# Attention group: order of the next unit's score matmuls relative to the query-stack wait on the tensor engine

A Trainium2 kernel in raw Bass, reviewed for correctness before it was run.

## The reference

~~~python
import jax, jax.numpy as jnp
from jax import lax
import numpy as np
D_MODEL = 1024
BATCH = 1
SEQ = 512
DEPTH = 2
DEC_BATCH = 1
DEC_SEQ = 256
PAST_LEN = 128
GRID_W = 64
EPS = 1e-6
GLA_HEADS = 4
GLA_KEY_DIM = D_MODEL // 2
GLA_VALUE_DIM = D_MODEL
GLA_DK = GLA_KEY_DIM // GLA_HEADS
GLA_DV = GLA_VALUE_DIM // GLA_HEADS
GATE_RANK = 16
GATE_NORMALIZER = 16.0
GLA_CHUNK = 64
ATT_HEAD_DIM = 64
ATT_Q_HEADS = D_MODEL // ATT_HEAD_DIM
ATT_KV_HEADS = 4
ATT_GROUP = ATT_Q_HEADS // ATT_KV_HEADS
ATT_Q_DIM = ATT_Q_HEADS * ATT_HEAD_DIM
ATT_KV_DIM = ATT_KV_HEADS * ATT_HEAD_DIM
ROPE_AXIS_DIM = ATT_HEAD_DIM // 2
ROPE_THETA = 10000.0
Q_BLOCK = 128
IN_SIZES = (GLA_KEY_DIM, GLA_KEY_DIM, GLA_VALUE_DIM, GATE_RANK, GATE_RANK, GLA_VALUE_DIM,
            ATT_Q_DIM, ATT_KV_DIM, ATT_KV_DIM, ATT_Q_DIM, D_MODEL, D_MODEL)
IN_DIM = sum(IN_SIZES)
kernel_name = 'hybrid_gla_axial_gqa_encoder'
def rmsnorm(x, g):
    xf = x.astype(jnp.float32)
    y = xf * lax.rsqrt(jnp.mean(xf * xf, axis=-1, keepdims=True) + EPS)
    return (y * g.astype(jnp.float32)).astype(x.dtype)
def split_points():
    pts, acc = [], 0
    for s in IN_SIZES[:-1]:
        acc += s
        pts.append(acc)
    return pts
def gla_scan(q, k, v, g, strict):
    B, H, T, dk = q.shape
    dv = v.shape[-1]
    n = T // GLA_CHUNK
    def to_chunks(a):
        return jnp.moveaxis(a.reshape(B, H, n, GLA_CHUNK, a.shape[-1]), 2, 0)
    idx = jnp.arange(GLA_CHUNK)
    mask = (idx[:, None] > idx[None, :]) if strict else (idx[:, None] >= idx[None, :])
    def step(S, inp):
        qi, ki, vi, gi = inp
        b = jnp.cumsum(gi, axis=2)
        diff = b[:, :, :, None, :] - b[:, :, None, :, :]
        decay = jnp.exp(jnp.where(mask[None, None, :, :, None], diff, -jnp.inf))
        A = jnp.einsum('bhic,bhjc,bhijc->bhij', qi, ki, decay)
        o = (jnp.einsum('bhij,bhjv->bhiv', A, vi)
             + jnp.einsum('bhic,bhcv->bhiv', qi * jnp.exp(b), S))
        b_last = b[:, :, -1:, :]
        S = (jnp.exp(b_last[:, :, 0, :])[..., None] * S
             + jnp.einsum('bhjc,bhjv->bhcv', ki * jnp.exp(b_last - b), vi))
        return S, o
    S0 = jnp.zeros((B, H, dk, dv), jnp.float32)
    _, o = lax.scan(step, S0, (to_chunks(q), to_chunks(k), to_chunks(v), to_chunks(g)))
    return jnp.moveaxis(o, 0, 2).reshape(B, H, T, dv)
def gla_branch(qa, ka, va, gfl, gbl, za, w_gate_f, b_gate_f, w_gate_b, b_gate_b,
               gla_norm_g, w_branch_a):
    B, T, _ = qa.shape
    def heads(a, d):
        return a.reshape(B, T, GLA_HEADS, d).transpose(0, 2, 1, 3).astype(jnp.float32)
    q = heads(qa, GLA_DK) * (GLA_DK ** -0.5)
    k = heads(ka, GLA_DK)
    v = heads(va, GLA_DV)
    gf = heads(jax.nn.log_sigmoid((gfl @ w_gate_f + b_gate_f).astype(jnp.float32)) / GATE_NORMALIZER, GLA_DK)
    gb = heads(jax.nn.log_sigmoid((gbl @ w_gate_b + b_gate_b).astype(jnp.float32)) / GATE_NORMALIZER, GLA_DK)
    flip = lambda a: jnp.flip(a, axis=2)
    o_f = gla_scan(q, k, v, gf, False)
    o_b = flip(gla_scan(flip(q), flip(k), flip(v), flip(gb), True))
    o = (o_f + o_b).transpose(0, 2, 1, 3)
    o = rmsnorm(o, gla_norm_g).reshape(B, T, GLA_VALUE_DIM).astype(za.dtype)
    return (o * jax.nn.silu(za)) @ w_branch_a
def axial_rope_angles(T):
    rows = T // GRID_W
    r = jnp.repeat(jnp.arange(rows, dtype=jnp.float32), GRID_W)
    c = jnp.tile(jnp.arange(GRID_W, dtype=jnp.float32), rows)
    nf = ROPE_AXIS_DIM // 2
    inv = ROPE_THETA ** (-jnp.arange(nf, dtype=jnp.float32) / nf)
    return r[:, None] * inv, c[:, None] * inv
def rotate(xs, ang):
    half = xs.shape[-1] // 2
    cos = jnp.cos(ang)[None, :, None, :]
    sin = jnp.sin(ang)[None, :, None, :]
    x1, x2 = xs[..., :half], xs[..., half:]
    return jnp.concatenate([x1 * cos - x2 * sin, x2 * cos + x1 * sin], axis=-1)
def apply_axial_rope(x, ang_r, ang_c):
    xf = x.astype(jnp.float32)
    out = jnp.concatenate([rotate(xf[..., :ROPE_AXIS_DIM], ang_r),
                           rotate(xf[..., ROPE_AXIS_DIM:], ang_c)], axis=-1)
    return out.astype(x.dtype)
def block_attention(q, k, v):
    B, T, _, dh = q.shape
    nb = T // Q_BLOCK
    qb = jnp.moveaxis(q.reshape(B, nb, Q_BLOCK, ATT_KV_HEADS, ATT_GROUP, dh), 1, 0)
    scale = ATT_HEAD_DIM ** -0.5
    def one(qblk):
        s = jnp.einsum('bqkgd,bskd->bkgqs', qblk, k).astype(jnp.float32) * scale
        p = jax.nn.softmax(s, axis=-1)
        return jnp.einsum('bkgqs,bskd->bqkgd', p.astype(v.dtype), v)
    o = lax.map(one, qb)
    return jnp.moveaxis(o, 0, 1).reshape(B, T, ATT_Q_DIM)
def attn_branch(qb, kb, vb, zb, q_norm_g, k_norm_g, w_branch_b):
    B, T, _ = qb.shape
    q = rmsnorm(qb.reshape(B, T, ATT_Q_HEADS, ATT_HEAD_DIM), q_norm_g)
    k = rmsnorm(kb.reshape(B, T, ATT_KV_HEADS, ATT_HEAD_DIM), k_norm_g)
    v = vb.reshape(B, T, ATT_KV_HEADS, ATT_HEAD_DIM)
    ang_r, ang_c = axial_rope_angles(T)
    q = apply_axial_rope(q, ang_r, ang_c)
    k = apply_axial_rope(k, ang_r, ang_c)
    o = block_attention(q, k, v)
    return (o * jax.nn.silu(zb)) @ w_branch_b
def layer(x, norm_g, w_in, w_gate_f, b_gate_f, w_gate_b, b_gate_b, gla_norm_g,
          q_norm_g, k_norm_g, w_branch_a, w_branch_b, w_out):
    h = rmsnorm(x, norm_g)
    proj = h @ w_in
    qa, ka, va, gfl, gbl, za, qb, kb, vb, zb, ma, mb = jnp.split(proj, split_points(), axis=-1)
    ya = gla_branch(qa, ka, va, gfl, gbl, za, w_gate_f, b_gate_f, w_gate_b, b_gate_b,
                    gla_norm_g, w_branch_a)
    yb = attn_branch(qb, kb, vb, zb, q_norm_g, k_norm_g, w_branch_b)
    merged = jax.nn.sigmoid(ma) * ya + jax.nn.sigmoid(mb) * yb
    return x + merged @ w_out
def trunk(x, norm_g, w_in, w_gate_f, b_gate_f, w_gate_b, b_gate_b, gla_norm_g,
          q_norm_g, k_norm_g, w_branch_a, w_branch_b, w_out, final_norm_g):
    for l in range(DEPTH):
        x = layer(x, norm_g[l], w_in[l], w_gate_f[l], b_gate_f[l], w_gate_b[l], b_gate_b[l],
                  gla_norm_g[l], q_norm_g[l], k_norm_g[l], w_branch_a[l], w_branch_b[l], w_out[l])
    return rmsnorm(x, final_norm_g)
def setup_inputs(seed: int = 0) -> dict:
    key = jax.random.key(seed)
    ks = jax.random.split(key, 16)
    f32 = jnp.float32
    nrm = lambda k, shape, s: jax.random.normal(k, shape, f32) * s
    return {
        'x_prompt': nrm(ks[0], (BATCH, SEQ, D_MODEL), 1.0),
        'x_sample': nrm(ks[1], (DEC_BATCH, DEC_SEQ, D_MODEL), 1.0),
        'norm_g': 1.0 + nrm(ks[2], (DEPTH, D_MODEL), 0.02),
        'w_in': nrm(ks[3], (DEPTH, D_MODEL, IN_DIM), D_MODEL ** -0.5),
        'w_gate_f': nrm(ks[4], (DEPTH, GATE_RANK, GLA_KEY_DIM), GATE_RANK ** -0.5),
        'b_gate_f': nrm(ks[5], (DEPTH, GLA_KEY_DIM), 0.1),
        'w_gate_b': nrm(ks[6], (DEPTH, GATE_RANK, GLA_KEY_DIM), GATE_RANK ** -0.5),
        'b_gate_b': nrm(ks[7], (DEPTH, GLA_KEY_DIM), 0.1),
        'gla_norm_g': 1.0 + nrm(ks[8], (DEPTH, GLA_DV), 0.02),
        'q_norm_g': 1.0 + nrm(ks[9], (DEPTH, ATT_HEAD_DIM), 0.02),
        'k_norm_g': 1.0 + nrm(ks[10], (DEPTH, ATT_HEAD_DIM), 0.02),
        'w_branch_a': nrm(ks[11], (DEPTH, GLA_VALUE_DIM, D_MODEL), GLA_VALUE_DIM ** -0.5),
        'w_branch_b': nrm(ks[12], (DEPTH, ATT_Q_DIM, D_MODEL), ATT_Q_DIM ** -0.5),
        'w_out': nrm(ks[13], (DEPTH, D_MODEL, D_MODEL), D_MODEL ** -0.5),
        'final_norm_g': 1.0 + nrm(ks[14], (D_MODEL,), 0.02),
    }
def reference(x_prompt, x_sample, norm_g, w_in, w_gate_f, b_gate_f, w_gate_b, b_gate_b,
              gla_norm_g, q_norm_g, k_norm_g, w_branch_a, w_branch_b, w_out, final_norm_g):
    y_prompt = trunk(x_prompt, norm_g, w_in, w_gate_f, b_gate_f, w_gate_b, b_gate_b, gla_norm_g,
                     q_norm_g, k_norm_g, w_branch_a, w_branch_b, w_out, final_norm_g)
    y_sample = trunk(x_sample, norm_g, w_in, w_gate_f, b_gate_f, w_gate_b, b_gate_b, gla_norm_g,
                     q_norm_g, k_norm_g, w_branch_a, w_branch_b, w_out, final_norm_g)
    return (y_prompt, y_sample)
_drawn_inputs = setup_inputs
def setup_inputs(seed=0):
    import zlib
    import numpy as np
    out = dict(_drawn_inputs(seed))
    spreads = {}
    factors = {'norm_g': 2.878,
     'b_gate_f': 3.768,
     'b_gate_b': 4.066,
     'gla_norm_g': 6.425,
     'q_norm_g': 8.0,
     'k_norm_g': 8.0,
     'final_norm_g': 2.877}
    for name, (base, spread) in spreads.items():
        noise = np.random.default_rng([zlib.crc32(name.encode()), seed]).standard_normal(out[name].shape)
        drawn = base * np.exp(spread * noise) if base else spread * noise
        out[name] = __import__('jax').numpy.asarray(drawn.astype(out[name].dtype))
    for name, factor in factors.items():
        out[name] = (out[name] * factor).astype(out[name].dtype)
    return out
~~~

## The kernel before

This version passed the check below.

Parts that the change does not touch are left out, as marked.

~~~python
from contextlib import contextmanager
import numpy as np
import concourse.bass as bass
from concourse import mybir
F32 = mybir.dt.float32
F32R = mybir.dt.float32r
U8 = mybir.dt.uint8
ALU = mybir.AluOpType
ACT = mybir.ActivationFunctionType
AX = mybir.AxisListType
P = 128
D = 1024
KT = D // P
SEQS = (512, 256)
TOK = sum(SEQS)
NT = TOK // P
NTP = SEQS[0] // P
NH = NT // 2
DEPTH = 2
EPS = 1e-6
HALF = 512
FH = TOK // 2
GH, GK, GV = 4, 128, 256
RANK = 16
GR = 2 * RANK
GATE_NORM = 16.0
LEVELS = (1, 2, 4, 8, 16, 32, 64, 128, 256)
NMASK = 7
CHUNK = 64
QUARTER = 32
AH, KVH, DH = 16, 4, 64
GROUP = AH // KVH
GRID_W, ROPE_THETA = 64, 10000.0
UNITS = NTP + 1
QK0_BANKS, GL_BANKS, QK1_FREE = ((6, 7, 0, 1), (2, 3, 6, 7)), (5, 4), (-5, -5, -3, -2, -2, -2, -1, 0)
OUT_BANKS = ((0, 1, 2, 3, 4, 5), (6, 7, 0, 1, 2, 3))
OUT_FREE = ((-5, -4, -3, -2, -1, 0), (None, None, -5, -4, -3, -2))
FIRST_BANKS = 4, 2, 4
H0_TURN, H1_TURN = 9, 4
Z_BANK, Z_AT = 6, (4, 2)
C_QKV, C_GATES, C_ZA, C_QB, C_ZB, C_MA, C_MB = 0, 2048, 2080, 3104, 4640, 5664, 6688
RING = 4
SKEW = 3
BGW = 256
BG_BANK = 5
J_Q, J_K, J_V, J_ZB, J_MA, J_MB, NBG = 0, 4, 5, 6, 10, 14, 18
BG_BLOCKS = 2 * KT
BG_TILES = BG_BLOCKS * NT
ROPE_GROUPS = 5
# ... lines 50 to 60 left out
GLA_FIRST = KT * NT
GLA_STEPS = len(LEVELS) + 1
GLA_GROUPS = 2 * GH + 1
GLA_TURN = GLA_FIRST + BG_TILES
GLA_DONE = spread(GLA_FIRST, GLA_STEPS, (1, GLA_FIRST + 4), (5, GLA_FIRST + KT * NT), (9, GLA_TURN - 6), (GLA_STEPS, GLA_TURN))
GATE_STEP = 3
ATT_FIRST, ATT_TAIL = (24, 6, 6, 6), 12
ATT_TILES = ((2, 2, 2, 7, 1, 2, 6, 2, 4, 3, 3, 6, 3, 3, 2, 2, 3, 2, 3, 2),) + 3 * (
    (4, 2, 2, 8, 2, 2, 6, 2, 6, 3, 3, 2, 4, 6, 3, 3, 6, 3, 6, 5),)
ATT_DONE = [[first + sum(tiles[:n + 1]) for n in range(GROUP * UNITS)] for first, tiles in zip(ATT_FIRST, ATT_TILES)]
ATT_DONE = [[u + (u % NT in (1, 5)) for u in done] for done in ATT_DONE]
ATT_PIECE = [done.index(KT * NT) for done in ATT_DONE]
for done, n in zip(ATT_DONE, ATT_PIECE):
    assert done[-1] == BG_TILES - ATT_TAIL and done[n - 1] == KT * NT - 2
Q_SLOT = 0, 1, 2, 0
Q_PARTS = [{3: (0, 1), 6: (2, 3), last: (4, 5)} for last in (11, 8, 8, 8)]
PAIR_END = (1, 3, 4)
ATT_START = [start_steps(0, first, done, BG_BLOCKS) for first, done in zip(ATT_FIRST, ATT_DONE)]
GLA_START = start_steps(GLA_FIRST // NT, GLA_FIRST, GLA_DONE, BG_BLOCKS)
BASE = 16512
R_X = BASE
R_ACT = R_X + NT * D * 4
R_W = R_ACT + 2 * KT * TOK * 4
R_V = R_W + 3 * RING * HALF * 4
R_M = R_V + NT * D * 4
R_O = R_M + NT * D * 4
R_G = R_O + 2 * KT * TOK * 4
R_S = R_G + NT * HALF * 4
ROW = TOK * 4
PER_TURN = {
# ... lines 91 to 123 left out
WRONG = {}
# ... lines 125 to 250 left out
def trunk(nc, x_prompt, x_sample, norm_g, w_in, w_gate_f, b_gate_f, w_gate_b, b_gate_b, gla_norm_g,
# ... lines 252 to 282 left out
    proj = nc.dram_tensor("proj", [P, NBG, NT, BGW], F32, kind="Internal")
# ... lines 284 to 314 left out
    R_T = R_O + 4 * ROW
    NSTAT = NT * (AH + KVH)
# ... lines 317 to 328 left out
    ps = nc.alloc_psum_tensor("ps", [P, 8 * HALF], F32)
# ... lines 330 to 346 left out
    def phase_end(eng, at, own, free=False):
        eng.drain().then_inc(own, 1)
        if own is s.pe_phase and free:
            for name in ("act_phase", "dve_phase", "pool_phase"):
                at.skip(name, 1)
            return
        if own is not s.pe_phase:
            eng.wait_ge(s.pe_phase, at("pe_phase"))
        if own is not s.act_phase:
            eng.wait_ge(s.act_phase, at("act_phase"))
        if own is not s.dve_phase:
            eng.wait_ge(s.dve_phase, at("dve_phase"))
        if own is not s.pool_phase:
            eng.wait_ge(s.pool_phase, at("pool_phase"))
        eng.sem_inc(s.passed, 1)
    with nc.Block() as block:
# ... lines 363 to 458 left out
        def _(pe):
# ... lines 460 to 522 left out
            def gemm_branch(m_hi, m_lo, turns=None, first=0, half_free=True, after=None, enter=None):
                pieces = [(c, piece) for c in range(4) for piece in range(2)]
                for k in range(KT):
                    pe.wait_ge(s.w_lo_done, at("w_lo_done"))
                    if k == KT // 2 and not half_free:
                        pe.wait_ge(s.turn_free, at.peek("turn_free", 2))
                    for c, piece in pieces:
# ... lines 530 to 540 left out
                        mm(out, w_hi[:, k % RING, col], m_hi(k, at0, n), start=(k == 0 and opens), stop=False, skip_group_check=True)
                        mm(out, w_hi[:, k % RING, col], m_lo(k, at0, n), start=False, stop=False, skip_group_check=True)
                        last = mm(out, w_lo[:, k % RING, col], m_hi(k, at0, n), start=False, stop=(k == KT - 1), skip_group_check=True)
                        if k == KT - 1 and (flat + n) % HALF == 0:
                            last.then_inc(s.gemm_ready, 1)
                        if turns and first <= k < first + 3 and piece == 1 and c % 2 == 1:
                            turns(2 * (k - first) + c // 2)
                    (last if k < KT - 1 else pe.drain()).then_inc(s.w_used, 1)
                    if after:
                        after(k)
                at.skip("drained", NT)
            def gemm_gates(half, b):
                pe.wait_ge(s.turn_free, at.peek("turn_free", 2))
                if half == 0:
                    pe.wait_ge(s.gate_w, at("gate_w"))
                tok = slice(half * FH, (half + 1) * FH)
                for k in range(KT):
                    mm(bank(b, FH), gw[:, k, :], act_hi[:, k, tok], start=(k == 0), stop=False)
                    last = mm(bank(b, FH), gw[:, k, :], act_lo[:, k, tok], start=False, stop=(k == KT - 1))
                last.then_inc(s.gemm_ready, 1)
                at.skip("drained", 1)
            def gemm_features_half(half, banks, behind, turns):
                tok = slice(half * FH, (half + 1) * FH)
                for k in range(KT):
                    pe.wait_ge(s.w_lo_done, at("w_lo_done"))
                    for c in range(4):
                        if k == 0:
                            pe.wait_ge(s.drained, at.peek("drained", c + 1 - behind))
                        col = slice(c * P, (c + 1) * P)
                        last = three_passes(bank(banks[c], FH), w_hi[:, k % RING, col], w_lo[:, k % RING, col],
                                            act_hi[:, k, tok], act_lo[:, k, tok], k == 0, k == KT - 1)
                        if k == KT - 1:
                            last.then_inc(s.gemm_ready, 1)
                    (last if k < KT - 1 else pe.drain()).then_inc(s.w_used, 1)
                    turns(k)
                at.skip("drained", 4)
            def gemm_output(first, banks, free, turns):
                for i in range(2 * KT):
                    k, c = divmod(i, 2)
                    pe.wait_ge(s.w_lo_done, at("w_lo_done"))
                    if first == 0 and k % (KT // 2) == 0 and c == 0:
                        pe.wait_ge(s.merged_lo, at("merged_lo", NT))
                    for n in range(NH):
                        b = banks[c * NH + n]
                        if k == 0 and free[c * NH + n] is not None:
                            pe.wait_ge(s.drained, at.peek("drained", free[c * NH + n]))
                        tok = slice((first + n) * P, (first + n + 1) * P)
                        last = three_passes(bank(b), o_hi[:, k, tok], o_lo[:, k, tok], w_hi[:, i % RING, :],
                                            w_lo[:, i % RING, :], k == 0, k == KT - 1)
                        if k == KT - 1:
                            last.then_inc(s.gemm_ready, 1)
                    (last if k < KT - 1 else pe.drain()).then_inc(s.w_used, 1)
                    turns(i)
                at.skip("drained", 2 * NH)
            def turn_normed(t, half, base, spare=0):
                if half == 0:
                    pe.wait_ge(s.hn_ready, at("hn_ready"))
                turn_step(hn[:, t % NH, half * HALF:(half + 1) * HALF], half, base, spare)
            def gemm_features():
                for k in range(KT):
                    pe.wait_ge(s.w_lo_done, at("w_lo_done"))
                    for b in range(8):
                        if k == 0:
                            pe.wait_ge(s.drained, at.peek("drained", QK1_FREE[b]))
                        col = slice(b // 2 * P, (b // 2 + 1) * P)
                        tok = slice(b % 2 * FH, (b % 2 + 1) * FH)
                        last = three_passes(bank(b, FH), w_hi[:, k % RING, col], w_lo[:, k % RING, col],
                                            act_hi[:, k, tok], act_lo[:, k, tok], k == 0, k == KT - 1)
                        if k == KT - 1:
                            last.then_inc(s.gemm_ready, 1)
                    (last if k < KT - 1 else pe.drain()).then_inc(s.w_used, 1)
                at.skip("drained", 8)
            def turn_step(src, m, base=6, spare=0):
                pe.wait_ge(s.turn_free, at.peek("turn_free", 1 - spare))
                at.skip("turn_free", 1)
                for j in range(4):
                    last = nc.tensor.transpose(ps[:, (base + m % 2) * HALF + j * P:(base + m % 2) * HALF + (j + 1) * P],
                                               src[:, j * P:(j + 1) * P], ident[:])
                last.then_inc(s.turned, 1)
            def half_of(src, half):
                return lambda t: turn_step(src[:, t, half * HALF:(half + 1) * HALF], t)
            def first_gates(d):
                if d == 0:
                    pe.wait_ge(s.gla_fix, at("gla_fix"))
                    pe.wait_ge(s.drained, at.peek("drained", 0))
                else:
                    pe.wait_ge(s.gate_used, at("gate_used"))
                for start, n in ((0, HALF), (HALF, TOK - HALF)):
                    z = Z_BANK * HALF + start
                    last = mm(ps[:, z:z + n], wg_fix[:, d, :], gl_t[:, start:start + n], start=True, stop=True)
                last.then_inc(s.gate_ready, 1)
            def gla_gates():
                pe.wait_ge(s.gla_fix, at("gla_fix"))
                pe.wait_ge(s.o_read, at("o_read"))
                for d, start, n in ((0, 0, HALF), (0, HALF, TOK - HALF), (1, 0, TOK - HALF), (1, TOK - HALF, HALF)):
                    z = 2 * HALF + d * TOK + start
                    last = mm(ps[:, z:z + n], wg_fix[:, d, :], gl_t[:, start:start + n], start=True, stop=True)
                last.then_inc(s.gate_ready, 1)
            def gla_levels(h, done, more):
                for n in range(GLA_STEPS):
                    pe.wait_ge(s.prod_free, at("prod_free"))
                    if n != 1:
                        pe.wait_ge(s.k_ready, at("k_ready"))
                    if n > 0:
                        pe.wait_ge(s.q_ready, at("q_ready"))
                    span = LEVELS[max(n - 1, 0)]
                    if span == 256:
                        for j in range(NTP):
                            i0, of = (2 * P, 0) if j < 2 else (0, 1)
                            last = mm(ps[:, j * 2 * P:(j + 1) * 2 * P], scaled[:, 4, j * P:(j + 1) * P],
                                      scaled[:, of, i0:i0 + 2 * P], start=True, stop=True)
                    elif span == 128:
                        for j in range(NT):
                            i = j ^ 1
                            last = mm(ps[:, j * P:(j + 1) * P], scaled[:, 4, j * P:(j + 1) * P],
                                      scaled[:, j % 2, i * P:(i + 1) * P], start=True, stop=True)
                    else:
                        chunk = QUARTER if span < QUARTER else CHUNK
                        for c in range(0, TOK, chunk):
                            to = c
                            if n == 0:
                                rhs = view(qk_t, h * (2 * TOK) + c, (1, chunk))
                            elif span == CHUNK:
                                to = c ^ CHUNK
                                rhs = scaled[:, c // CHUNK % 2, to:to + chunk]
                            else:
                                rhs = view(scaled, TOK + c, (2 * span, chunk // (2 * span)), (span - TOK, 2), (1, span))
                            last = mm(ps[c % P:c % P + chunk, to:to + chunk], scaled[:, 4, c:c + chunk], rhs, start=True, stop=True)
                    last.then_inc(s.prod, 1)
                    background(done[n - 1] if n else GLA_FIRST, done[n])
                    if more and n == GATE_STEP:
                        gla_gates()
            def gla_values(h):
                pe.wait_ge(s.a_ready, at("a_ready"))
                for i in range(NT):
                    out = ps[:, 2 * HALF + i * GV:2 * HALF + (i + 1) * GV]
                    terms = [(amat[:, i, :], i), (aoff1[:, i ^ 1, :], i ^ 1)]
                    if i < NTP:
                        terms += [(aoff2[:, j, i % 2, :], j) for j in ((2, 3) if i < 2 else (0, 1))]
                    for n, (a, j) in enumerate(terms):
                        last = mm(out, a, view(va, h * GV + j * D, (1, GV)), start=(n == 0), stop=(n == len(terms) - 1))
                last.then_inc(s.gla_o, 1)
            def turn_keys():
                pe.wait_ge(s.k_staged, at("k_staged"))
                for t in range(NT):
                    last = nc.tensor.transpose(ps[:, t * P:(t + 1) * P], view(k_st, t * P, (1, P)), ident[:])
                last.then_inc(s.k_turned, 1)
            def turn_queries(g, pair, tiles, b):
                for t in tiles:
                    col = g * (GROUP * DH) + pair * P
                    last = nc.tensor.transpose(ps[:, b * HALF + (t - tiles[0]) * P:b * HALF + (t - tiles[0] + 1) * P],
                                               q[:, t, col:col + P], ident[:])
                last.then_inc(s.q_turned, 1)
            def attention_group(g):
                def scores(n):
                    h, u = divmod(n, UNITS)
                    out = bank(n % 2)
                    if u < NTP:
                        parts = [(out, u, slice(0, SEQS[0]))]
                    else:
                        parts = [(out[:, i * 256:(i + 1) * 256], NTP + i, slice(SEQS[0], TOK)) for i in range(2)]
                    for o, t, keys in parts:
                        lhs = q_hl[:, Q_SLOT[h], t * P:(t + 1) * P]
                        mm(o, lhs, k_hh[:, keys], start=True, stop=False)
                        last = mm(o, lhs, k_ll[:, keys], start=False, stop=True)
                    last.then_inc(s.score, 1)
                def turn_p(n):
                    pe.wait_ge(s.exp_done, at("exp_done"))
                    pe.wait_ge(s.pt_lo_ready, at.peek("pt_lo_ready", -1))
                    if n - 1 in Q_PARTS[g]:
                        pe.wait_ge(s.q_stack, at("q_stack"))
                    for j in range(4):
                        place = j if n % UNITS < NTP else j % 2 * 2 + j // 2
                        last = nc.tensor.transpose(bank(pt_bank(n))[:, place * P:(place + 1) * P],
                                                   pr[:, n % 2, j * P:(j + 1) * P], ident[:])
                    last.then_inc(s.pr_turned, 1)
                def values(n):
                    h, u = divmod(n, UNITS)
                    if pairs_before(n) == 0:
                        pe.wait_ge(s.v_ready, at("v_ready"))
                    pe.wait_ge(s.pt_lo_ready, at.peek("pt_lo_ready", 0))
                    pe.wait_ge(s.o_summed, at("o_summed"))
                    nk, key, hi, lo = (4, 0, pt_hi, pt_lo) if u < NTP else (2, NTP, ps_hi, ps_lo)
                    for j in range(nk):
                        both = view(v_hl, (key + j) * 3 * DH + h % 2 * DH, (1, 2 * DH))
                        mm(ps[:, 3 * HALF:3 * HALF + 2 * P], both, hi[:, j, :], start=(j == 0), stop=False)
                        last = mm(ps[:, 3 * HALF:3 * HALF + 2 * P], both, lo[:, j, :], start=False, stop=(j == nk - 1))
                    last.then_inc(s.pv_done, 1)
                done, total = ATT_DONE[g], GROUP * UNITS
                pe.wait_ge(s.q_stack, at("q_stack", 2))
                pe.wait_ge(s.k_stack, at("k_stack", 2))
                for n in range(2):
                    scores(n)
                gate_background(18 if g == 0 else 0, ATT_FIRST[g])
                for n in range(total):
                    turn_p(n)
                    if n + 2 < total:
                        scores(n + 2)
                    if n in Q_PARTS[g]:
                        pe.wait_ge(s.pt_lo_ready, at.peek("pt_lo_ready", 0))
                        turn_queries(g, 1, Q_PARTS[g][n], pt_bank(n + 1))
                    if n == total - 1 and g + 1 < KVH:
                        turn_keys()
                        pe.wait_ge(s.pt_lo_ready, at.peek("pt_lo_ready", 0))
                        turn_queries(g + 1, 0, range(4), pt_bank(n + 1))
                    if n >= total - 2 and g + 1 == KVH:
                        turn_step(va[:, n - total + 2, 0:HALF], n - total + 2, 0)
                    if n > 0 and (n - 1) % UNITS in PAIR_END:
                        values(n - 1)
                    gate_background(done[n - 1] if n else ATT_FIRST[g], done[n])
                    at.skip("pt_lo_ready", 1)
                if g + 1 < KVH:
                    gate_background(done[-1], done[-1] + 4)
                    values(total - 1)
                    turn_queries(g + 1, 0, range(4, NT), pt_bank(total + 1))
                    gate_background(done[-1] + 4, BG_TILES)
                    return
                for t in range(2, NT):
                    gate_background(done[-1] + 2 * t - 4, done[-1] + 2 * t - 2)
                    if t == 3:
                        values(total - 1)
                    turn_step(va[:, t, 0:HALF], t, 0)
                gate_background(done[-1] + 2 * NT - 4, BG_TILES)
            def after_attention(t):
                if t == 0:
                    pe.wait_ge(s.turn_free, at.peek("turn_free", 2))
                if t == 3:
                    pe.wait_ge(s.o_summed, at.peek("o_summed", 1))
            def va_second(t):
                if t == 0:
                    pe.wait_ge(s.bg_free, at.peek("bg_free", 3))
                half_of(va, 1)(t)
            pe.sem_inc(s.w_used, RING)
            pe.wait_ge(s.ident_in, at("ident_in", 16))
            for t in range(NH):
                for half in range(2):
                    turn_normed(t, half, FIRST_BANKS[t], 2 if t > 0 else 0)
            for layer in range(DEPTH):
                gemm_gates(0, GL_BANKS[0])
                def second_half(k):
                    if H1_TURN <= k < H1_TURN + NH:
                        for half in range(2):
                            turn_normed(NH + k - H1_TURN, half, 2)
                gemm_features_half(0, QK0_BANKS[0], 7, second_half)
                gemm_gates(1, GL_BANKS[1])
                gemm_features_half(1, QK0_BANKS[1], 7, lambda k: None)
                gemm_features()
                for d in range(2):
                    def gates_at(k, d=d):
                        if k == Z_AT[d]:
                            first_gates(d)
                    gemm_tokens(lambda k, t: act_hi[:, k, t * P:(t + 1) * P], lambda k, t: act_lo[:, k, t * P:(t + 1) * P], after=gates_at)
                phase_end(pe, at, s.pe_phase, free=True)
                pe.wait_ge(s.gate_used, at("gate_used"))
                at.skip("o_read", 1)
                background(0, GLA_FIRST, turned=2)
                for h in range(GH - 1):
                    gla_levels(h, GLA_DONE, True)
                    pe.wait_ge(s.gate_used, at("gate_used", 2))
                    gla_values(h)
                gla_levels(GH - 1, GLA_DONE, False)
                gla_values(GH - 1)
                phase_end(pe, at, s.pe_phase, free=True)
                background(0, KT * NT)
                pe.wait_ge(s.o_read, at.peek("o_read", 2))
                pe.sem_inc(s.passed, 1)
                with at.repeat(ROPE_GROUPS // 2, "rope background"):
                    background(0, KT * NT, BG_BANK - 3, spare=1)
                    background(0, KT * NT, spare=1)
                phase_end(pe, at, s.pe_phase, free=True)
                pe.wait_ge(s.rot2_free, at("rot2_free", 3 * NT))
                pe.wait_ge(s.bg_free, at.peek("bg_free", 0))
                turn_queries(0, 0, range(4), pt_bank(0))
                turn_queries(0, 0, range(4, NT), pt_bank(1))
                gate_background(0, 8)
                turn_keys()
                gate_background(8, 18)
                for g in range(KVH):
                    attention_group(g)
                o_parts = (lambda k, at0, n: o_hi[:, k, at0:at0 + n]), (lambda k, at0, n: o_lo[:, k, at0:at0 + n])
                b_parts = ((lambda k, at0, n: b_hi[k // (KT // 2)][:, k % (KT // 2), at0:at0 + n]),
                           (lambda k, at0, n: view(b_lo, at0 // P * D + k * P, (D, n // P), (1, P))))
                gemm_branch(*o_parts, va_second, half_free=False, enter=after_attention)
                pe.wait_ge(s.ob_ready, at("ob_ready"))
                gemm_branch(*o_parts, half_of(zb, 0), first=2)
                pe.wait_ge(s.turn_free, at.peek("turn_free", 2))
                gemm_branch(*b_parts, half_of(zb, 1), half_free=False)
                gemm_branch(*b_parts)
                gemm_output(0, OUT_BANKS[0], OUT_FREE[0], lambda i: None)
                def first_half(i):
                    if layer + 1 < DEPTH and H0_TURN <= i < H0_TURN + 2 * NH:
                        turn_normed((i - H0_TURN) // 2, (i - H0_TURN) % 2, 4)
                gemm_output(NH, OUT_BANKS[1], OUT_FREE[1], first_half)
        @block.scalar
        def _(act):
            at = Counts("scalar", act, drained=8, bg_free=3)
            act.sem_inc(s.bg_free, 3)
            act.sem_inc(s.o_read, 2)
            act.sem_inc(s.stored, 16)
            A = nc.scalar.activation
            def split(k, width=HALF):
                slot = (k + SKEW) % RING
                act.wait_ge(s.w_slot[slot], at(f"w_slot{slot}", 16))
                act.wait_ge(s.w_used, at("w_used"))
                A(w_hi[:, slot, 0:width], w_raw[:, slot, 0:width], ACT.Copy).then_inc(s.w_hi_done, 1)
            def gate_weights():
                act.wait_ge(s.gate_w_in, at("gate_w_in", 16))
                A(view(gw, 0, (P, KT), (GR, 3), (1, GR)), view(gw_raw, 0, (GR, KT), (0, 3), (1, GR)), ACT.Copy).then_inc(s.gate_w_hi, 1)
            def load_norm(g, start, layer):
                act.dma_start(g_row[:], rows_of(g, start, D)).then_inc(s.g_in, 16)
                if layer < DEPTH:
                    ld = w_in.shape[2]
                    act.dma_start(gw_raw[:], bass.AP(w_in.tensor, layer * (D * ld) + C_GATES, [[ld, P], [P * ld, KT], [1, GR]])).then_inc(s.gate_w_in, 16)
            def copy_sum(func, bank0, b):
                A(stg[:, 2 * b:2 * b + 2, :].rearrange("p a b -> p (a b)"), bank(bank0 + b), func).then_inc(s.bg_free, 1)
            def copy_sums(func, bank0):
                for b in range(3):
                    copy_sum(func, bank0, b)
                act.wait_ge(s.bg_free, at("bg_free", 3))
            def store(j, bank0=BG_BANK):
                act.wait_ge(s.w_used, at.peek("w_used", 1))
                act.wait_ge(s.stored, at("stored", 16))
                copy_sums(ACT.Copy, bank0)
                store_sums(j)
            def store_sums(j):
                act.dma_start(bass.AP(proj, j * (NT * BGW), [[NBG * NT * BGW, P], [1, NT * BGW]]),
                              stg[:].rearrange("p a b -> p (a b)")).then_inc(s.stored, 16)
            def all_stored():
                act.wait_ge(s.stored, at.peek("stored", 16))
            def param(dst, src):
                act.dma_start(dst, src).then_inc(s.param, 16)
            def rsqrt_seed(n, of=st, first=0):
                act.wait_ge(s.stat_v, at("stat_v"))
                A(of[:, 2, first:first + n], of[:, 1, first:first + n], ACT.Sqrt).then_inc(s.stat_root, 1)
            def sum_squares(t):
                for half in range(2):
                    last = A(hn[:, t % NH, half * HALF:(half + 1) * HALF], x[:, t, half * HALF:(half + 1) * HALF], ACT.Square,
                             accum_out=st[:, 0, half * NT + t:half * NT + t + 1])
                if t % NH == NH - 1:
                    last.then_inc(s.stat_sum, 1)
            def turn_hi(dst, m, t, k0=0, base=6):
                act.wait_ge(s.turned, at("turned"))
                A(dst[:, k0:k0 + 4, t * P:(t + 1) * P],
                  ps[:, (base + m % 2) * HALF:(base + 1 + m % 2) * HALF].rearrange("p (a b) -> p a b", a=4), ACT.Copy).then_inc(s.turn_hi, 1)
            def gated_hi(half, t):
                act.wait_ge(s.b_gated, at("b_gated"))
                at.skip("turned", 1)
                A(b_hi[half][:, :, t * P:(t + 1) * P], view(q, t * D + half * HALF, (P, 4), (1, P)), ACT.Copy).then_inc(s.turn_hi, 1)
            def merged_high(half, b):
                act.wait_ge(s.merged_ready, at("merged_ready"))
                start = half * (NT * HALF) + b * HALF
                A(view(o_hi, start, (1, HALF)), view(merged, start, (1, HALF)), ACT.Copy).then_inc(s.merged_hi, 1)
            def skip_banks(n):
                at.skip("gemm_ready", n)
                at.skip("drained", n)
            def splits():
                for k in range(KT):
                    split(k)
            def first_magnitude(d):
                if d == 0:
                    act.wait_ge(s.gla_fix, at("gla_fix"))
                act.wait_ge(s.gate_ready, at("gate_ready"))
                A(view(gate, d * TOK, (1, TOK)), ps[:, Z_BANK * HALF:Z_BANK * HALF + TOK], ACT.Abs, bias=bg_fix[:, d:d + 1]).then_inc(s.gate_abs, 1)
            def gate_magnitudes():
                act.wait_ge(s.gla_fix, at("gla_fix"))
                act.wait_ge(s.gate_ready, at("gate_ready"))
                for d in range(2):
# ... lines 908 to 941 left out
            def gla_levels(h, start, more):
                for n in range(GLA_STEPS):
                    if n == 5:
                        store(2 * h + 1)
                        if not more:
                            fetch_qk(4)
                    if 1 <= n < len(LEVELS):
# ... lines 949 to 959 left out
                    if more and n == GATE_STEP + 6:
                        gate_decays()
                    if not more and n < 8 and n != 4:
                        fetch_qk(n)
                at.skip("totals", NMASK)
                if not more:
                    rsqrt_seed(NSTAT, st_qk)
                act.wait_ge(s.prod, at("prod", GLA_STEPS))
# ... lines 968 to 989 left out
            def attention_group(g):
# ... lines 991 to 1029 left out
                if g == 0:
                    splits_done = 1
                    for i in (1, 2):
                        split(i, BGW)
                        splits_done += 1
                total = GROUP * UNITS
                exp_scores(0)
                splits_at(-1)
                for n in range(total):
                    if n + 1 < total:
                        exp_scores(n + 1)
                    copy_pt(n)
                    if n in Q_PARTS[g]:
                        high_queries(1, Q_PARTS[g][n], pt_bank(n + 1))
                    if n > 0 and (n - 1) % UNITS in PAIR_END:
                        copy_low(n - 1)
                    if n == total - 1 and g + 1 < KVH:
                        high_keys()
                        high_queries(0, range(4), pt_bank(n + 1))
                    if n >= total - 2 and g + 1 == KVH:
                        turn_hi(o_hi, n - total + 2, n - total + 2, 0, 0)
                    for b in {ATT_PIECE[g]: (0, 1), ATT_PIECE[g] + 1: (2,)}.get(n, ()):
                        piece(0, b)
                    splits_at(n)
                ahead = [i for i in range(BG_BLOCKS) if ATT_START[g][i] == total] if g + 1 == KVH else []
                if ahead:
                    split(ahead[0], HALF)
                    turn_hi(o_hi, 2, 2, 0, 0)
                copy_low(total - 1)
                if g + 1 < KVH:
                    high_queries(0, range(4, NT), pt_bank(total + 1))
                    splits_at(total)
                for t in range(3, NT) if ahead else ():
                    turn_hi(o_hi, t, t, 0, 0)
# ... lines 1064 to 1245 left out
        def _(pool):
            at = Counts("gpsimd", pool)
            G = nc.gpsimd
# ... lines 1249 to 1362 left out
        def _(dve):
            at = Counts("vector", dve, drained=8, prod_free=1, rot2_free=2, o_summed=1)
            V = nc.vector
            def rsqrt_begin(n, size, of=st, settled=False, first=0):
                if not settled:
                    dve.drain().then_inc(s.dve_chain, 1)
                    dve.wait_ge(s.dve_chain, at("dve_chain"))
# ... lines 1370 to 1493 left out
            def gla_levels(h, more):
                first_queries(h)
                for n in range(GLA_STEPS):
# ... lines 1497 to 1501 left out
                    if more and GATE_STEP + 4 <= n < GATE_STEP + 6:
                        gate_sum(n - GATE_STEP - 4)
                    if not more and 3 <= n < 8:
                        square_sums(n - 3)
                    if not more and n == 8:
                        dve.wait_ge(s.param, at("param", 4 * 16))
                        dve.sem_inc(s.passed, 1)
                        rope_tables()
                at.skip("q_ready", 1)
                dve.drain().then_inc(s.a_ready, 1)
                if not more:
                    rsqrt_begin(NSTAT, DH, st_qk)
                    rsqrt_end(NSTAT, st_qk, st_qk[:, 0, 0:NSTAT])
# ... lines 1515 to 1594 left out
            def attention_group(g):
# ... lines 1596 to 1605 left out
                def sum_parts(n):
# ... lines 1607 to 1614 left out
                    at.skip("o_summed", 1)
                total = GROUP * UNITS
                for n in range(2):
                    row_max(n)
                for n in range(total):
                    if n + 2 < total:
                        row_max(n + 2)
                    lower_part(n)
                    if n in Q_PARTS[g]:
                        low_queries(1, Q_PARTS[g][n], pt_bank(n + 1))
                    if n > 0 and (n - 1) % UNITS in PAIR_END:
                        sum_parts(n - 1)
                    if n == total - 1 and g + 1 < KVH:
                        low_keys()
                        low_queries(0, range(4), pt_bank(n + 1))
                    if n >= total - 2 and g + 1 == KVH:
                        turn_lo(o_hi, o_lo, [(n - total + 2, n - total + 2)], 0, 0)
                if g + 1 == KVH:
                    turn_lo(o_hi, o_lo, [(2, 2)], 0, 0)
                sum_parts(total - 1)
                dve.sem_inc(s.group_free, 1)
                if g + 1 == KVH:
                    turn_lo(o_hi, o_lo, [(t, t) for t in range(3, NT)], 0, 0)
                if g + 1 < KVH:
                    low_queries(0, range(4, NT), pt_bank(total + 1))
            def gate_inverse():
                dve.wait_ge(s.o_summed, at.peek("o_summed", 0))
# ... lines 1642 to 1739 left out
INPUTS = ["x_prompt", "x_sample", "norm_g", "w_in", "w_gate_f", "b_gate_f", "w_gate_b", "b_gate_b", "gla_norm_g",
# ... lines 1741 to 1756 left out
def kernel(**inputs):
# ... lines 1758 to 1762 left out
    aps = [nc.dram_tensor(name, a.shape, mybir.dt.from_np(a.dtype), kind="ExternalInput").ap()
           for name, a in arrays.items()]
    outs = [nc.dram_tensor(name, (1, n, D), F32, kind="ExternalOutput").ap()
            for name, n in zip(("y_prompt", "y_sample"), SEQS)]
    trunk(nc, *aps, *outs)
    assert not WRONG, WRONG
    result = run_bass_kernel_spmd(nc, [arrays], core_ids=[0]).results[0]
    return result["y_prompt"], result["y_sample"]
~~~

## The change

In attention steps that follow a query transpose, the tensor engine waits on `q_stack` before it may reuse the transpose bank, and it idles during that wait. The change issues the score matmuls of unit `n + 2` inside `turn_p(n)`, ahead of that wait, so that they fill the gap. The main loop skips its own `scores(n + 2)` call in those steps, so each unit is still scored once and in the same order.

~~~diff
--- before.py
+++ after.py
@@ -707,8 +707,9 @@
                 def turn_p(n):
                     pe.wait_ge(s.exp_done, at("exp_done"))
                     pe.wait_ge(s.pt_lo_ready, at.peek("pt_lo_ready", -1))
                     if n - 1 in Q_PARTS[g]:
+                        scores(n + 2)
                         pe.wait_ge(s.q_stack, at("q_stack"))
                     for j in range(4):
                         place = j if n % UNITS < NTP else j % 2 * 2 + j // 2
                         last = nc.tensor.transpose(bank(pt_bank(n))[:, place * P:(place + 1) * P],
@@ -733,9 +734,9 @@
                     scores(n)
                 gate_background(18 if g == 0 else 0, ATT_FIRST[g])
                 for n in range(total):
                     turn_p(n)
-                    if n + 2 < total:
+                    if n + 2 < total and n - 1 not in Q_PARTS[g]:
                         scores(n + 2)
                     if n in Q_PARTS[g]:
                         pe.wait_ge(s.pt_lo_ready, at.peek("pt_lo_ready", 0))
                         turn_queries(g, 1, Q_PARTS[g][n], pt_bank(n + 1))
~~~

## The check

The check is the build for the chip, then a run in the instruction-level simulator with its race detector on. The run must end, and the outputs must be finite and agree with the reference within bounds. The ways it can end:

A. it passes
B. a data race: two accesses to the same memory (SBUF, PSUM or DRAM) that nothing orders, a PSUM bank conflict among them
C. a semaphore race: a wait that different increments can meet, or an increment or clear that is not ordered with a wait and can change what the wait sees
D. deadlock or hang: instructions wait on each other for ever, whether the build finds the cycle, the simulator stops, or the run times out
E. NaN or inf turns up in an output or on the way
F. wrong values: finite, but they differ from the reference by more than the check allows
G. a read of memory that was never written or still holds another tile's data, or an access out of bounds
H. the build refuses the kernel: no space, an operand or instruction that the hardware rules do not allow, or a check of the builder such as low-precision accumulation
I. the chip stops the program with an error

## The review, before the run

**Which steps change.** `Q_PARTS` has keys 3, 6 and 11 for group 0, and 3, 6 and 8 for groups 1 to 3. The moved call therefore runs at n = 4, 7, 12 in group 0 and at n = 4, 7, 9 in the others. It scores units 6, 9, 14 and 6, 9, 11. All are below `total` = 4 × 5 = 20, so dropping the bound check inside `turn_p` is harmless.

**Counts.** The loop's call is guarded by `n - 1 not in Q_PARTS[g]`, so every unit is scored exactly once and in order. `scores` consumes no `at` count. Increments of `s.score` and waits on `q_stack` keep their totals. PE waits for less than before ahead of the scores, so no new waiting cycle appears.

**Score banks.** `scores(n + 2)` writes bank `n % 2`, last read by the row maximum and the exponent of unit n. The call stays behind `pe.wait_ge(s.exp_done, at("exp_done"))`, which covers unit n. That is the same protection as before.

**Transpose bank.** `turn_queries` at step n−1 writes `pt_bank(n)`. The transposes of `turn_p(n)` still follow the `q_stack` wait, so the bank is not overwritten early.

**Query operand.** `q_stack` has a second purpose: it tells PE that the stacked queries are in `q_hl`. `scores` reads `q_hl[:, Q_SLOT[h], t * P:(t + 1) * P]` and has no wait of its own. `UNITS` is 5 and `Q_SLOT` is (0, 1, 2, 0). Pair 1 (heads 2 and 3) goes into slots 2 and 0.

- n = 4: unit 6 is h = 1, u = 1, slot 1. This is pair 0, covered by the group's opening `at("q_stack", 2)`. Safe.
- n = 7: unit 9 is h = 1, u = 4, slot 1, tiles 4 and 5. Also pair 0. Safe.
- n = 9, groups 1 to 3: unit 11 is h = 2, u = 1, slot 2, tile 1. Tiles 0 and 1 were turned at step 3 and waited for in `turn_p(4)`. Safe. Unit 14 comes at n = 12, after the wait for tiles 4 and 5 in `turn_p(9)`.
- n = 12, group 0: unit 14 is h = 2, u = 4. The branch `NTP + i` picks tiles 4 and 5 of slot 2. Those are exactly the tiles of `last: (4, 5)` with `last` = 11, turned one step earlier. Their only wait is the `q_stack` in `turn_p(12)`, which now comes after the matmuls that read them.

**Other orderings at n = 12.**

- `exp_done` for unit 12 comes from ACT's `exp_scores(n + 1)` at n = 11. That runs before `copy_pt(11)` and `high_queries(1, (4, 5), ...)`.
- `at.peek("pt_lo_ready", -1)` is relative value 11, meaning `lower_part(10)`. DVE runs `low_queries` after `lower_part(11)`.
- `values` is not called at n = 11, because 10 % 5 = 0 is not in `PAIR_END`.
- Background in step 11 covers tiles 58 to 64 and enters block 10. With `SKEW` 3, its weights should be split when block 7 starts, near step 6, so `w_lo_done` says nothing about step 11. The helper and the Pool program are not shown; this path is unread.

PE program order cannot help, because the writers are other engines. The six background tiles may give the queries time to land, but elapsed time is not an order. If the read comes early, it sees stale or unwritten bytes in slot 2. The race detector should report the unordered write and read of `q_hl` before any output comparison.

**Numerics and build.** Shapes, dtypes and matmul flags are unchanged.

**Least trust:** `scores(n + 2)` ahead of `pe.wait_ge(s.q_stack, at("q_stack"))` at group 0, n = 12.

A 6%, B 85%, C 1%, D 1%, E 2%, F 2%, G 2%, H 1%, I 0%

Forecast: B

## The result

The version failed with a data race.

~~~text
RaceCondition: Single-core race (core 0)
WRITE(q_hl_88) without proper synchronization with prior op READ(q_hl_88) which is PE instruction #3845, but this WRITE is only synchronized with PE instructions through #3831.
Prior Instruction I-5493 :  PE Matmult out=[dt.float32@ps_set:[[4096, 128], [1, 256]]] in=[dt.float32r@k_ll_86_set+512:[[768, 128], [1, 256]], dt.float32r@q_hl_88_set+2048:[[2304, 128], [1, 128]]] start_tensor_calc=False stop_tensor_calc=True tile_size=(128, 128) tile_position=(0, 0) 
Current Instruction I-16494 : ACT Activation wait:S[q_turned]>=5 out=[dt.float32r@q_hl_88_set+2048:[[2304, 64], [1, 256]]] in=[dt.float32@ps_set+1024:[[4096, 64], [1, 256]], 0, 1, 0] func=ActivationFunctionType.Copy 
~~~

## The repair

A later version passed the same check. Against the failing version:

~~~diff
--- before.py
+++ after.py
@@ -698,23 +698,26 @@
                     if u < NTP:
                         parts = [(out, u, slice(0, SEQS[0]))]
                     else:
                         parts = [(out[:, i * 256:(i + 1) * 256], NTP + i, slice(SEQS[0], TOK)) for i in range(2)]
                     for o, t, keys in parts:
                         lhs = q_hl[:, Q_SLOT[h], t * P:(t + 1) * P]
                         mm(o, lhs, k_hh[:, keys], start=True, stop=False)
                         last = mm(o, lhs, k_ll[:, keys], start=False, stop=True)
                     last.then_inc(s.score, 1)
+                def scores_ahead(n):
+                    return Q_PARTS[g].get(n - 1, (4, 5)) != (4, 5)
                 def turn_p(n):
                     pe.wait_ge(s.exp_done, at("exp_done"))
                     pe.wait_ge(s.pt_lo_ready, at.peek("pt_lo_ready", -1))
+                    if scores_ahead(n):
+                        scores(n + 2)
                     if n - 1 in Q_PARTS[g]:
-                        scores(n + 2)
                         pe.wait_ge(s.q_stack, at("q_stack"))
                     for j in range(4):
                         place = j if n % UNITS < NTP else j % 2 * 2 + j // 2
                         last = nc.tensor.transpose(bank(pt_bank(n))[:, place * P:(place + 1) * P],
                                                    pr[:, n % 2, j * P:(j + 1) * P], ident[:])
                     last.then_inc(s.pr_turned, 1)
                 def values(n):
                     h, u = divmod(n, UNITS)
                     if pairs_before(n) == 0:
@@ -729,19 +732,19 @@
                     last.then_inc(s.pv_done, 1)
                 done, total = ATT_DONE[g], GROUP * UNITS
                 pe.wait_ge(s.q_stack, at("q_stack", 2))
                 pe.wait_ge(s.k_stack, at("k_stack", 2))
                 for n in range(2):
                     scores(n)
                 gate_background(18 if g == 0 else 0, ATT_FIRST[g])
                 for n in range(total):
                     turn_p(n)
-                    if n + 2 < total and n - 1 not in Q_PARTS[g]:
+                    if n + 2 < total and not scores_ahead(n):
                         scores(n + 2)
                     if n in Q_PARTS[g]:
                         pe.wait_ge(s.pt_lo_ready, at.peek("pt_lo_ready", 0))
                         turn_queries(g, 1, Q_PARTS[g][n], pt_bank(n + 1))
                     if n == total - 1 and g + 1 < KVH:
                         turn_keys()
                         pe.wait_ge(s.pt_lo_ready, at.peek("pt_lo_ready", 0))
                         turn_queries(g + 1, 0, range(4), pt_bank(n + 1))
                     if n >= total - 2 and g + 1 == KVH:
~~~

## Which parts matter

Each of these was run through the same check:

- only the part of the repair at lines 707 to 707 (from `def turn_p(n):`) of the failing version: failed with a data race, as before
- the repair without its part at lines 710 to 711 (from `if n - 1 in Q_PARTS[g]:`) of the failing version: failed with a data race, as before
- the repair without its part at lines 738 to 738 (from `if n + 2 < total and n - 1 not in Q_PARTS[g]:`) of the failing version: deadlocked ("DeadlockException: Deadlock detected! / simulate(): machine quiescent with 22 timeline(s) still parked — deadlock: /   core 0 I-16536: parked on DeviceAcquire { device: Engine { engine: Activation, component: WAIT_STAGE }, role: OTHER, parts: DeviceParts { mask: 65535, mode: 0 } }")

## Why

**The fault.** The change put `scores(n + 2)` ahead of `pe.wait_ge(s.q_stack, at("q_stack"))` in every step where `n - 1 in Q_PARTS[g]`. That wait protects two things: the reuse of the transpose bank, and the arrival of the stacked queries in `q_hl`. `scores` reads `q_hl[:, Q_SLOT[h], t * P:(t + 1) * P]` and contains no wait of its own.

In group 0 the last key of `Q_PARTS` is 11, so the moved call also runs at n = 12. There it scores unit 14. With `UNITS` = 5 this is h = 2, u = 4, which reads slot 2, tiles 4 and 5. Those are the tiles turned one step earlier, at n = 11.

**The message.** Both operands fit this trip.

- The PE read starts at `q_hl_88_set+2048`. A row has 2304 elements, three slots of 768, and 2048 = 2 × 768 + 4 × 128: slot 2, tile 4.
- The keys start at 512 and 256 wide results go to the start of bank 0 (14 % 2), as the short-sequence branch gives.
- The ACT write covers 256 columns from the same offset: tiles 4 and 5. It waits for `q_turned` at 5. PE increments `q_turned` once per call: twice before the first group, then at n = 3, 6 and 11. The fifth is the turn at n = 11.

ACT therefore knows only of PE work up to an early instruction, #3831, while the read is #3845. The intended order is write, then read. In the simulated run the read came first, so the detector reports the later write against the earlier read.

**The repair.** `scores_ahead(n)` is true only when the part turned at n − 1 exists and is not `(4, 5)`. The early call stays at n = 4 and 7, which score units 6 and 9, both in slot 1 from pair 0. At n = 12 the score matmuls go back to the main loop, after the `q_stack` wait. This restores the order itself; it does not merely silence the detector. It also returns n = 9 of groups 1 to 3 to the late order. Unit 11 there reads tile 1, waited for in `turn_p(4)`, so by the code that step did not need it; leaving it early is not run.

**The parts.**

- The definition alone is unused, and the race remained.
- Without the edit in `turn_p`, the early call at n = 12 remains, and so did the race.
- Without the edit of the main loop's condition, n = 12 of group 0 calls `scores` nowhere. Unit 14 is never scored and `s.score` is one short for that group. That run deadlocked.

So the edit in `turn_p` removes the race, and the loop edit keeps one score call per unit.

A reading of that deadlock: `scores(19)`, issued at n = 17, brings the count only to 19. PE then reaches `turn_p(19)`, which waits for `exp_done`, before any score call of the next group. The twentieth exponent presumably needs the twentieth score. PE would thus wait for ACT, and ACT for an increment that PE has not reached in code order. The waits inside `row_max` and `exp_scores` are in lines left out, so this chain is not confirmed.

**Not settled.** Which bytes the early read returned, and whether the output would have left its bounds, are not shown. Why the synchronised point is exactly #3831 is not either, since `gate_background` is left out.

## On a chip

Yes, it could do harm: the Trainium skill's overview page says engines run in parallel and synchronise only through semaphores, and the message shows that none orders this read with ACT's write. If PE arrived first, the scores of unit 14 in group 0 would use old contents of slot 2; how often that would happen on a chip is not run.

## The review in hindsight

The review chose the right letter and the exact trip. The deciding step was to list every n at which the moved call runs, turn n + 2 into head, unit, slot and tiles, and compare those tiles with the part turned at n − 1: "n = 12, group 0: unit 14 is h = 2, u = 4." It did this for each key of `Q_PARTS`, which separated the one unsafe trip from those it found safe at n = 4, 7 and 9; the repair keeps 4 and 7 early.

It also checked whether `exp_done`, `pt_lo_ready`, `values` or the background's weight waits could order the read by another route. The last of these ran through lines left out, and it said so. Its remark that the six background tiles "may give the queries time to land" was rightly not counted as an order; in the run the read came before the write.

## What to carry to other kernels

When work is moved ahead of a semaphore wait, list everything that wait protected, operands as well as the buffer named beside it, and check each against what the moved code reads and writes. Work out the indices for every trip: here only n = 12 of group 0 read what had been turned one step earlier, while n = 4 and 7 passed the check in the early position. When a call is split between two places, check that every step that needs the call makes it in exactly one of them; with one edit left out, a step made the call in neither place and the run deadlocked.
